# A change to a kernel

A Trainium2 kernel in Tile. Each change is traced through the code before it is run; then its result is given, and at the end why.

## The reference

~~~python
import math
import jax, jax.numpy as jnp
from jax import lax
import numpy as np
D_MODEL = 1024
BATCH = 1
SEQ = 512
DEPTH = 2
N_MIXERS = 2
N_HEADS = 16
HEAD_DIM = D_MODEL // N_HEADS
Q_BLOCK = 128
SSM_GROUP = 16
N_GROUPS = D_MODEL // SSM_GROUP
STATE = 64
D_FF = ((8 * D_MODEL // 3 + 127) // 128) * 128
CONV_W = 3
N_ATTN = (DEPTH + 1) // 2
N_SSM = DEPTH // 2
EPS = 1e-6
DT_MIN = 1e-3
DT_MAX = 1e-1
kernel_name = "hybrid_stickbreak_s5_convffn_adaln"
def rms_norm(x, g):
    xf = x.astype(jnp.float32)
    y = xf * lax.rsqrt(jnp.mean(xf * xf, axis=-1, keepdims=True) + EPS)
    return (y * g.astype(jnp.float32)).astype(x.dtype)
def modulate(h, shift, scale):
    return h * (1 + scale[:, None, :]) + shift[:, None, :]
def stick_breaking_attention(h, w_qkv, w_o):
    b, s, d = h.shape
    q, k, v = jnp.split(h @ w_qkv, 3, axis=-1)
    to_heads = lambda t: t.reshape(b, s, N_HEADS, HEAD_DIM).transpose(0, 2, 1, 3)
    q, k, v = to_heads(q), to_heads(k), to_heads(v)
    kf = k.astype(jnp.float32)
    vf = v.astype(jnp.float32)
    n_blk = s // Q_BLOCK
    qb = q.reshape(b, N_HEADS, n_blk, Q_BLOCK, HEAD_DIM).transpose(2, 0, 1, 3, 4)
    key_pos = jnp.arange(s)
    scale = HEAD_DIM ** -0.5
    def block(args):
        q_blk, blk_idx = args
        q_pos = blk_idx * Q_BLOCK + jnp.arange(Q_BLOCK)
        z = jnp.einsum('bhqd,bhkd->bhqk', q_blk.astype(jnp.float32), kf) * scale
        mask = key_pos[None, :] < q_pos[:, None]
        log_beta = jax.nn.log_sigmoid(z)
        log_1mb = jnp.where(mask, jax.nn.log_sigmoid(-z), 0.0)
        suffix = lax.cumsum(log_1mb, axis=3, reverse=True) - log_1mb
        w = jnp.where(mask, jnp.exp(log_beta + suffix), 0.0)
        o = jnp.einsum('bhqk,bhkd->bhqd', w, vf)
        return o.astype(h.dtype)
    o = lax.map(block, (qb, jnp.arange(n_blk)))
    o = o.transpose(1, 0, 3, 2, 4).reshape(b, s, d)
    return o @ w_o
def s5_ssm(h, w_in, a_re, a_im, log_dt, b_re, b_im, c_re, c_im, d_skip, w_glu, b_glu, w_o):
    b, s, d = h.shape
    u = h @ w_in
    uf = u.astype(jnp.float32)
    ug = uf.reshape(b, s, N_GROUPS, SSM_GROUP)
    lam = lax.complex(a_re.astype(jnp.float32), a_im.astype(jnp.float32))
    dt = jnp.exp(log_dt.astype(jnp.float32))[:, None]
    lam_bar = jnp.exp(lam * dt)
    b_mat = lax.complex(b_re.astype(jnp.float32), b_im.astype(jnp.float32))
    b_bar = ((lam_bar - 1) / lam)[..., None] * b_mat
    bu = jnp.einsum('gph,bsgh->bsgp', b_bar, ug.astype(jnp.complex64))
    a_seq = jnp.broadcast_to(lam_bar, (1, s, N_GROUPS, STATE))
    def combine(e1, e2):
        a1, x1 = e1
        a2, x2 = e2
        return a2 * a1, a2 * x1 + x2
    _, states = lax.associative_scan(combine, (a_seq, bu), axis=1)
    c_mat = lax.complex(c_re.astype(jnp.float32), c_im.astype(jnp.float32))
    y = jnp.einsum('ghp,bsgp->bsgh', c_mat, states).real.reshape(b, s, d)
    y = (y + d_skip.astype(jnp.float32) * uf).astype(h.dtype)
    z = jax.nn.gelu(y)
    g = z * jax.nn.sigmoid(z @ w_glu + b_glu)
    return g @ w_o
def conv_ffn(h, w_up, conv_w, conv_b, w_down):
    up = h @ w_up
    up = lax.conv_general_dilated(
        up, conv_w[:, None, :], window_strides=(1,), padding=[(CONV_W - 1, 0)],
        dimension_numbers=('NWC', 'WIO', 'NWC'), feature_group_count=2 * D_FF) + conv_b
    gate, val = jnp.split(up, 2, axis=-1)
    return (jax.nn.silu(gate) * val) @ w_down
def setup_inputs(seed: int = 0) -> dict:
    key = jax.random.key(seed)
    ks = iter(jax.random.split(key, 40))
    nrm = lambda shape, std: jax.random.normal(next(ks), shape, jnp.float32) * std
    D, G, P, H, F = D_MODEL, N_GROUPS, STATE, SSM_GROUP, D_FF
    n_idx = jnp.arange(P, dtype=jnp.float32)
    inp = {}
    inp["x"] = nrm((BATCH, SEQ, D), 1.0)
    inp["c"] = nrm((BATCH, D), 1.0)
    inp["norm_mix"] = 1.0 + nrm((DEPTH, D), 0.02)
    inp["norm_ffn"] = 1.0 + nrm((DEPTH, D), 0.02)
    inp["w_mod"] = nrm((DEPTH, D, 6 * D), 0.5 * D ** -0.5)
    inp["b_mod"] = nrm((DEPTH, 6 * D), 0.02)
    inp["w_qkv"] = nrm((N_ATTN, D, 3 * D), D ** -0.5)
    inp["w_o_attn"] = nrm((N_ATTN, D, D), D ** -0.5)
    inp["w_in_ssm"] = nrm((N_SSM, D, D), D ** -0.5)
    inp["a_re"] = -0.5 + nrm((N_SSM, G, P), 0.01)
    inp["a_im"] = math.pi * n_idx + nrm((N_SSM, G, P), 0.01)
    inp["log_dt"] = jax.random.uniform(next(ks), (N_SSM, G), jnp.float32,
                                       math.log(DT_MIN), math.log(DT_MAX))
    inp["b_re"] = nrm((N_SSM, G, P, H), (2 * H) ** -0.5)
    inp["b_im"] = nrm((N_SSM, G, P, H), (2 * H) ** -0.5)
    inp["c_re"] = nrm((N_SSM, G, H, P), (2 * P) ** -0.5 * 4.0)
    inp["c_im"] = nrm((N_SSM, G, H, P), (2 * P) ** -0.5 * 4.0)
    inp["d_skip"] = nrm((N_SSM, D), 1.0)
    inp["w_glu"] = nrm((N_SSM, D, D), D ** -0.5)
    inp["b_glu"] = nrm((N_SSM, D), 0.02)
    inp["w_o_ssm"] = nrm((N_SSM, D, D), D ** -0.5)
    inp["w_up"] = nrm((DEPTH, D, 2 * F), D ** -0.5)
    inp["conv_w"] = nrm((DEPTH, CONV_W, 2 * F), CONV_W ** -0.5)
    inp["conv_b"] = nrm((DEPTH, 2 * F), 0.02)
    inp["w_down"] = nrm((DEPTH, F, D), F ** -0.5)
    inp["norm_out"] = 1.0 + nrm((D,), 0.02)
    inp["w_fin"] = nrm((D, 2 * D), 0.5 * D ** -0.5)
    inp["b_fin"] = nrm((2 * D,), 0.02)
    return inp
def reference(x, c, norm_mix, norm_ffn, w_mod, b_mod, w_qkv, w_o_attn, w_in_ssm,
              a_re, a_im, log_dt, b_re, b_im, c_re, c_im, d_skip, w_glu, b_glu, w_o_ssm,
              w_up, conv_w, conv_b, w_down, norm_out, w_fin, b_fin):
    c_act = jax.nn.silu(c)
    for i in range(DEPTH):
        mod = c_act @ w_mod[i] + b_mod[i]
        sh1, sc1, g1, sh2, sc2, g2 = jnp.split(mod, 6, axis=-1)
        h = modulate(rms_norm(x, norm_mix[i]), sh1, sc1)
        j = i // N_MIXERS
        if i % N_MIXERS == 0:
            y = stick_breaking_attention(h, w_qkv[j], w_o_attn[j])
        else:
            y = s5_ssm(h, w_in_ssm[j], a_re[j], a_im[j], log_dt[j], b_re[j], b_im[j],
                       c_re[j], c_im[j], d_skip[j], w_glu[j], b_glu[j], w_o_ssm[j])
        x = x + g1[:, None, :] * y
        h = modulate(rms_norm(x, norm_ffn[i]), sh2, sc2)
        x = x + g2[:, None, :] * conv_ffn(h, w_up[i], conv_w[i], conv_b[i], w_down[i])
    fin = c_act @ w_fin + b_fin
    sh, sc = jnp.split(fin, 2, axis=-1)
    return modulate(rms_norm(x, norm_out), sh, sc)
_drawn_inputs = setup_inputs
def setup_inputs(seed=0):
    import zlib
    import numpy as np
    out = dict(_drawn_inputs(seed))
    spreads = {}
    factors = {'norm_mix': 8.0,
     'norm_ffn': 7.087,
     'a_re': 64.0,
     'b_im': 2.688,
     'c_im': 2.677,
     'b_glu': 64.0,
     'conv_b': 7.45,
     'norm_out': 8.333,
     'b_re': 2.978,
     'c_re': 2.949,
     'b_fin': 2.902}
    for name, (base, spread) in spreads.items():
        noise = np.random.default_rng([zlib.crc32(name.encode()), seed]).standard_normal(out[name].shape)
        drawn = base * np.exp(spread * noise) if base else spread * noise
        out[name] = __import__('jax').numpy.asarray(drawn.astype(out[name].dtype))
    for name, factor in factors.items():
        out[name] = (out[name] * factor).astype(out[name].dtype)
    return out
~~~

## The kernel

This version passes the check below. Parts that the changes do not touch are left out, as marked.

~~~python
import math
from contextlib import ExitStack
import concourse.bass as bass
import concourse.tile as tile
from concourse import mybir
F32 = mybir.dt.float32
F32R = mybir.dt.float32r
BF16 = mybir.dt.bfloat16
I32 = mybir.dt.int32
AF = mybir.ActivationFunctionType
ALU = mybir.AluOpType
PSUM = bass.MemoryType.PSUM
DRAM = bass.MemoryType.DRAM
P = 128
T = 512
D = 1024
KD = D // P
F = 2816
NF = F // P
NH = 16
HD = 64
NG = 64
NPAIR = NG // 2
CH = 8
NC = T // CH
EPS = 1e-6
# ... lines 27 to 37 left out
def trunk(tc, I, out, tap=lambda *a: None):
    with ExitStack() as ctx:
        _trunk(ctx, tc, I, out, tap)
def _trunk(ctx, tc, I, out, tap):
    nc = tc.nc
    V, S, G, PE, SP = nc.vector, nc.scalar, nc.gpsimd, nc.tensor, nc.sync
    def pool(name, bufs=1, **kw):
# ... lines 45 to 49 left out
    np_ = pool("np")
    mm = pool("mm", 6, space=PSUM)
    aux = pool("aux", 2, space=PSUM)
    dram = pool("dram", space=DRAM)
    def bank(p=None, name="ps"):
        p = p or mm
        return p.tile([P, 512], F32, tag="b", name=name)
    x = [xp.tile([P, T], F32, tag=f"x{k}", name=f"x{k}") for k in range(KD)]
    small = cp.tile([P, NSMALL], F32, tag="small", name="small")
    consts = cp.tile([P, 272], F32, tag="consts", name="consts")
    gctx = ExitStack()
# ... lines 61 to 71 stand in the diff
    ones = cp.tile([P, P], F32, tag="ones", name="ones")
    V.memset(ones, 1.0)
    epst = cp.tile([P, 1], F32, tag="epst", name="epst")
    V.memset(epst, EPS)
    identb = cp.tile([P, P], BF16, tag="identb", name="identb")
    maskb = cp.tile([P, P], BF16, tag="maskb", name="maskb")
    V.tensor_copy(identb, ident)
    V.tensor_copy(maskb, maskf)
    S.activation(cact, cact, AF.Silu)
# ... lines 81 to 83 left out
    def load_w(src, n=D, l_eng=None, name="w"):
        raw = wp.tile([P, D], F32, tag="wraw", bufs=3, name=name + "_r")
        wh = wp.tile([P, D], F32R, tag="wH", bufs=NW, name=name + "_h")
        wl = wp.tile([P, D], F32R, tag="wL", bufs=NW, name=name + "_l")
        SP.dma_start(raw[:, :n], src)
        S.activation(wh[:, :n], raw[:, :n], AF.Copy)
        (l_eng or V).tensor_tensor(wl[:, :n], raw[:, :n], wh[:, :n].bitcast(F32), ALU.subtract)
        return wh, wl
    def mm3(ps, lhs, rhs, start, stop):
        (ah, al), (bh, bl) = lhs, rhs
        PE.matmul(ps, ah, bh, start=start, stop=False)
        PE.matmul(ps, ah, bl, start=False, stop=False)
        PE.matmul(ps, al, bh, start=False, stop=stop)
    def wk(w, k):
        return w[0][:, k * P:(k + 1) * P], w[1][:, k * P:(k + 1) * P]
# ... lines 99 to 108 stand in the diff
    def mcol(l, v, j):
        return l * 48 + v * 8 + j
    bgq = []
    for l, v in [(0, 2), (0, 3), (0, 4), (0, 5)] + [(1, v) for v in range(6)] + [(2, 0), (2, 1)]:
        for j in range(KD):
            bgq.append((mcol(l, v, j), None))
        bgq.append((None, mcol(l, v, 0)))
    def bg(n):
        while n > 0 and bgq:
            c, f = bgq.pop(0)
            if c is None:
                gemv_fin(f)
            else:
                gemv_step(c)
                n -= 1
        if bgq and bgq[0][0] is None:
            gemv_fin(bgq.pop(0)[1])
    def scale_of(name, l, base):
        a = cp.tile([P, KD], F32, tag=f"A{name}{l}", name=f"A{name}{l}")
        V.scalar_tensor_tensor(a, mod[:, base:base + KD], 1.0, sm(name, l * KD), ALU.add, ALU.mult)
        return a
    HALF = (slice(0, T // 2), slice(T // 2, T))
    FULL = slice(0, T)
    def new_acc():
        return np_.tile([P, T], F32, tag="acc", bufs=1, name="acc")
    def acc_sq(acc, k, cr=FULL):
# ... lines 135 to 203 stand in the diff
            w = load_w(wsrc(mt), n=n, name=f"{nm}{mt}")
            ps = bank(name=f"{nm}{mt}")
            run(ps, w, FULL)
# ... lines 207 to 220 stand in the diff
            fp = fc.enter_context(tc.tile_pool(name=f"ffn{l}", bufs=1, reuse_waits="tile"))
            def up_w(i, s):
                r = (l * 2 * NF + 2 * i + s) * P
                return load_w(I["w_up"][r:r + P, :], name=f"up{l}_{i}_{s}"), bank(name=f"up{l}_{i}_{s}")
            def conv(i, s, ps):
                mt = s * NF + i
                ca = fp.tile([P, T], F32, tag=f"ca{s}", bufs=2, name=f"ca{s}")
                cw = _OFF["conv_w"] + l * 3 * 2 * NF + mt
                cb = _OFF["conv_b"] + l * 2 * NF + mt
# ... lines 230 to 234 left out
            def glu(i, j, cg, cv):
# ... lines 236 to 240 left out
                S.activation(gh, m, AF.Copy)
                V.tensor_tensor(gl, m, gh.bitcast(F32), ALU.subtract)
                return gh, gl
            i0 = 0
            step = None
            for gi, gn in enumerate((8, 8, 6)):
                gs = []
                i = i0
                if gi == 0:
# ... lines 250 to 256 stand in the diff
                        gs.append(glu(q, q, *(conv(q, s, hd[2 * q + s][3]) for s in range(2))))
                    i = 2
                    step = prep(fc) if prep else (lambda: None)
                for i in range(i, i0 + gn):
                    av = []
                    for s in range(2):
                        w, ps = up_w(i, s)
                        for k in range(KD):
                            mm3(ps, wk(w, k), (h[0][k], h[1][k]), k == 0, k == KD - 1)
                        av.append(conv(i, s, ps))
                    gs.append(glu(i, i - i0, *av))
                    bg(3)
                    step()
# ... lines 270 to 297 stand in the diff
                    mm3(vb[i], (h[0][k][:, tt * P:(tt + 1) * P], h[1][k][:, tt * P:(tt + 1) * P]),
                        (w[0][:, nb * 512:(nb + 1) * 512], w[1][:, nb * 512:(nb + 1) * 512]), k == 0, k == KD - 1)
            vn = ap.tile([P, 4, D], F32, tag="vn", name="vn")
            for i in range(8):
                nb, tt = divmod(i, 4)
                dst = vn[:, tt, nb * 512:(nb + 1) * 512]
                if i % 2:
                    V.tensor_copy(dst, vb[i])
                else:
                    S.activation(dst, vb[i], AF.Copy)
            tap("vn", vn)
            scale = HD ** -0.5
            oT = [None] * 8
# ... lines 311 to 317 stand in the diff
                    t = ap.tile([P, T], F32, tag=nm, bufs=2, name=f"{nm}T{pr}")
                    if s:
                        V.tensor_copy(t, ps)
                    else:
                        S.activation(t, ps, AF.Copy)
                    r.append(t)
                return r
            def att(pr, qT, kT):
                w = [[None] * 4 for _ in range(2)]
                for i in range(4):
                    n = (i + 1) * P
                    zs = []
                    for h2 in range(2):
                        r = slice(h2 * HD, (h2 + 1) * HD)
                        z = bank(aux, f"z{pr}_{i}_{h2}")
                        PE.matmul(z[:, :n], qT[r, i * P:(i + 1) * P], kT[r, :n], start=True, stop=False)
                        zs.append(z)
# ... lines 335 to 342 stand in the diff
                        V.tensor_tensor_scan(om[:, :n][:, ::-1], om[:, :n][:, ::-1], om[:, :n][:, ::-1], 1.0, ALU.mult, ALU.bypass)
                        G.tensor_tensor(be[:, :n], be[:, :n], om[:, 1:n + 1], ALU.mult)
                        w[h2][i] = be
                wT = [[None] * 3 for _ in range(2)]
                for gi, js in enumerate(((0,), (1,), (2, 3))):
                    for h2 in range(2):
                        pt = bank(name=f"t{pr}_{h2}_{gi}")
# ... lines 350 to 361 left out
                for j in range(4):
                    for h2 in range(2):
                        src = wT[h2][min(j, 2)]
                        src = src[:, 256:384] if j == 3 else src[:, :T - j * P]
                        hd = (2 * pr + h2) * HD
                        PE.matmul(po[h2 * HD:(h2 + 1) * HD, j * P:], vn[:, j, hd:hd + HD], src, start=j == 0, stop=j == 3)
                o = ap.tile([P, T], F32, tag=f"o{pr}", name=f"oT{pr}")
                S.activation(o, po, AF.Copy)
                tap(f"o{pr}", o)
                oT[pr] = o
            qk = proj(0)
            for pr in range(8):
# ... lines 374 to 390 stand in the diff
        E = G
        def v32(tag, n=NPAIR, dt=F32, bufs=1):
            return pp.tile([P, n], dt, tag=tag, bufs=bufs, name=tag)
        def expo(dst, src, tg):
            xx, k, r, p = (v32(f"e{q}") for q in range(4))
            ki = v32("eki", dt=I32)
            MAGIC = 12582912.0
            V.tensor_scalar(xx, src, -87.0, 88.0, ALU.max, ALU.min)
            V.tensor_scalar(k, xx, 1.4426950408889634, MAGIC, ALU.mult, ALU.add)
# ... lines 400 to 409 left out
        def gen():
# ... lines 411 to 432 left out
            def cmul(orr, oi, ar, ai, br, bi, t1, t2, e=E):
                e.tensor_tensor(t1, ar, br, ALU.mult)
                e.tensor_tensor(t2, ai, bi, ALU.mult)
                e.tensor_tensor(orr, t1, t2, ALU.subtract)
                e.tensor_tensor(t1, ar, bi, ALU.mult)
                e.tensor_tensor(t2, ai, br, ALU.mult)
                e.tensor_tensor(oi, t1, t2, ALU.add)
            pw = pp.tile([P, 2, 9, NPAIR], F32, tag="pw", name="pw")
# ... lines 441 to 448 left out
            def sq(d, sr, si_):
# ... lines 450 to 475 left out
            pt_ = tc1.enter_context(tc.tile_pool(name="prept", bufs=1, reuse_waits="tile"))
            HP = NPAIR // 2
            for hb in range(2):
                ps_ = slice(hb * HP, (hb + 1) * HP)
                tb = pt_.tile([P, 2, HP, NC], F32, tag="tb", name="tb")
                tt = pt_.tile([P, 2, HP, 32], F32, tag="tt", name="tt")
# ... lines 482 to 494 left out
                E.tensor_scalar(ns, tb[:, 1], -1.0, 0.0, ALU.mult, ALU.add)
                put(2, ns)
                rho = pt_.tile([P, HP, NC], F32, tag="rho", name="rho")
                E.memset(rho[:, :, 0:1], 0.0)
                E.tensor_copy(rho[:, :, 1:], mag[:, ps_].rearrange("p (q o) -> p q o", o=1).to_broadcast([P, HP, NC - 1]))
                put(3, rho)
                yield
# ... lines 502 to 509 stand in the diff
                for q, nm in enumerate(("b_re", "b_im", "c_re", "c_im")):
                    SP.dma_start(bc[:, q, :, :].rearrange("p a b -> p (a b)"), I[nm][:, bi * 64:(bi + 1) * 64])
                def br(ap, n):
                    return ap.rearrange("p (q o) -> p q o", o=1).to_broadcast([P, 4, n])
                bb = pb.tile([P, 2, 4, 16], F32, tag="bb", bufs=2, name="bb")
                t1 = pb.tile([P, 4 * 144], F32, tag="t1", name="t1")
                t2 = pb.tile([P, 4 * 144], F32, tag="t2", name="t2")
# ... lines 517 to 535 stand in the diff
                    return v.rearrange("p q (a o) -> p q a o", o=1).to_broadcast([P, 4, 9, 16])
                def cv(ri):
                    return bc[:, 2 + ri].rearrange("p q (o h) -> p q o h", o=1).to_broadcast([P, 4, 9, 16])
                E.tensor_tensor(v4(t1, 9), cv(0), cpv(0), ALU.mult)
                E.tensor_tensor(v4(t2, 9), cv(1), cpv(1), ALU.mult)
                E.tensor_tensor(cl[:, 0], v4(t1, 9), v4(t2, 9), ALU.subtract)
                E.tensor_tensor(v4(t1, 9), cv(0), cpv(1), ALU.mult)
                E.tensor_tensor(v4(t2, 9), cv(1), cpv(0), ALU.mult)
                E.tensor_tensor(v4(t1, 9), v4(t1, 9), v4(t2, 9), ALU.add)
                E.tensor_scalar(cl[:, 1], v4(t1, 9), -1.0, 0.0, ALU.mult, ALU.add)
                SP.dma_start(sC[bi].rearrange("p r n -> p (r n)"), cl.rearrange("p r q a h -> p (r q a h)"))
                yield
                bt = pb.tile([P, 2, 512], F32, tag="bt", name="bt")
# ... lines 549 to 555 stand in the diff
                bd = pb.tile([P, 2, 4, 32], F32, tag="bd", name="bd")
                E.memset(bd, 0.0)
                for g2 in range(2):
                    rr = slice(g2 * 64, g2 * 64 + 64)
                    E.tensor_copy(bd[rr, :, :, g2 * 16:g2 * 16 + 16], bb[rr])
                pk = bank(aux, f"pk{bi}")
# ... lines 562 to 597 stand in the diff
                    d["B"] = sp.tile([P, 2, 512], F32, tag="pB", bufs=2, name="pB")
                    d["R"] = sp.tile([P, 4, 256], F32, tag="pR", bufs=2, name="pR")
                    d["T"] = sp.tile([P, 8, P], F32, tag="pT", bufs=2, name="pT")
# ... lines 601 to 617 stand in the diff
                    for q in range(4):
                        for ri in range(2):
                            for g2 in range(2):
                                PE.matmul(pv[g2 * 64:g2 * 64 + 64, ri * 256 + q * 64:ri * 256 + q * 64 + 64],
                                          d["B"][:, ri, q * P + g2 * 64:q * P + g2 * 64 + 64], u[:, 2 * q + g2, :], start=True, stop=True)
                    R = d["R"]
                    v2 = pv.rearrange("p (r n) -> p r n", r=2)
                    cosb = R[:, 0:1, :].to_broadcast([P, 2, 256])
                    def tmp(tag):
                        return sp.tile([P, 2, 256], F32, tag=tag, name=tag)
# ... lines 628 to 641 left out
                def st_out(bi):
# ... lines 643 to 645 left out
                    for q in range(4):
                        for g2 in range(2):
                            rr = slice(g2 * 64, g2 * 64 + 64)
                            PE.matmul(py[rr, q * P:(q + 1) * P], u[:, 2 * q + g2, :], d["T"][:, 2 * q + g2, :], start=q == 0, stop=False)
                    for ri in range(2):
                        for q in range(4):
                            for g2 in range(2):
                                rr = slice(g2 * 64, g2 * 64 + 64)
                                PE.matmul(py[rr, q * P:(q + 1) * P], st[rr, ri, q, :], d["C"][rr, ri, q, 16:144], start=False, stop=ri == 1 and q == 3)
                    yn = d["yn"] = sp.tile([P, 8, 4, 16], F32, tag="yn", bufs=2, name="yn")
                    S.activation(yn.rearrange("p i q h -> p q i h"), py.rearrange("p (q i h) -> p q i h", q=4, i=8), AF.Copy)
                def st_tr(bi):
                    yn = blk[bi]["yn"]
                    pz = bank(aux, f"pz{bi}")
                    for i in range(8):
                        for g2 in range(2):
                            rr = slice(g2 * 64, g2 * 64 + 64)
# ... lines 663 to 678 stand in the diff
                    if 0 <= s_ - 1 < 8:
                        st_out(s_ - 1)
                    if s_ + 1 < 8:
                        st_load(s_ + 1)
                    if 0 <= s_ - 2 < 8:
# ... lines 684 to 697 stand in the diff
                def zsplit(k):
                    S.activation(zh[0][k], zf[k], AF.Copy)
                    V.tensor_tensor(zh[1][k], zf[k], zh[0][k].bitcast(F32), ALU.subtract)
                def glu_k(k):
                    for mt in range(4):
                        mm3(gb[mt], wk(gw[mt], k), (zh[0][k], zh[1][k]), k == 0, k == KD - 1)
# ... lines 704 to 713 left out
            gz = []
            for mt in range(KD):
                if mt < 4:
                    ps = gb[mt]
                else:
                    w = load_w(I["w_glu"][mt * P:(mt + 1) * P, :], name=f"wgl{mt}")
                    ps = bank(name=f"glu{mt}")
                    for k in range(KD):
                        mm3(ps, wk(w, k), (zh[0][k], zh[1][k]), k == 0, k == KD - 1)
                sg = gp.tile([P, T], F32, tag="sg", bufs=2, name="sgl")
                S.activation(sg, ps, AF.Sigmoid, bias=sm("b_glu", mt, 1))
                V.tensor_tensor(sg, sg, zf[mt], ALU.mult)
                gh = gp.tile([P, T], F32R, tag=f"gzH{mt}", name=f"gzH{mt}")
                gl = gp.tile([P, T], F32R, tag=f"gzL{mt}", name=f"gzL{mt}")
                S.activation(gh, sg, AF.Copy)
# ... lines 729 to 761 stand in the diff
    def pack(w):
        k, m = w.shape
        return w.reshape(k // P, P, m // P, P).transpose(2, 1, 0, 3).reshape(m, k)
    def vec(v):
        return v.reshape(-1, P).T
    def pairs(v):
        return v.reshape(NPAIR, 2 * 64).T
    def pairs16(v):
        return v.reshape(NPAIR, P, 16).transpose(1, 0, 2).reshape(P, NPAIR * 16)
    i = {k: np.asarray(v) for k, v in i.items()}
    g = np.arange(D).reshape(8, 4, 2, 16)
    perm = g.transpose(0, 2, 1, 3).reshape(D)
# ... lines 774 to 815 left out
def kernel(**inputs):
    import numpy as np
    import concourse.bacc as bacc
    from concourse.bass_utils import run_bass_kernel_spmd
    arrays = {f"in_{k}_dram": v for k, v in _layout(inputs).items()}
    nc = bacc.Bacc("TRN2", target_bir_lowering=False, num_devices=1)
# ... lines 822 to 828 stand in the diff
    return np.ascontiguousarray(o.T).reshape(1, T, D)
~~~

## The check

Each version is built for the chip and then run in the instruction-level simulator with its race detector on. The run must end, and the outputs must be finite and agree with the reference within bounds. A version can fail by a data race, a semaphore race, a deadlock, NaN or inf, wrong values, a read of memory that it has not written, or a refusal by the build. The simulator fills memory that was never written with NaN and refuses most reads of bytes that still belong to an earlier tile. Tile gives a tile its slot at its first write; tiles of one tag take their slots in the order in which the code first writes them, while other ready work may be reordered; a deadlock over slots is found when the kernel is built.

## Change 1, to the kernel above

~~~diff
--- before.py
+++ after.py
@@ -61,11 +61,11 @@
     gvp = gctx.enter_context(tc.tile_pool(name="gemv", bufs=1, side="right"))
     cact = gvp.tile([P, D], F32, tag="cact", name="cact")
     junk = gvp.tile([P, D], BF16, tag="junk", name="junk")
+    SP.dma_start(cact, I["c"].to_broadcast([P, D]))
     for k in range(KD):
         SP.dma_start(x[k], I["xT"][k * P:(k + 1) * P, :])
-    SP.dma_start(cact, I["c"].to_broadcast([P, D]))
+    SP.dma_start(consts, I["consts"])
     SP.dma_start(small, I["small"])
-    SP.dma_start(consts, I["consts"])
     ident = consts[:, 0:128]
     maskf = consts[:, 128:256]
     delta = consts[:, 256:272]
@@ -99,10 +99,12 @@
     raw = cp.tile([P, 112], F32, tag="modraw", name="modraw")
     mod = cp.tile([P, 112], F32, tag="mod", name="mod")
     G.memset(raw, 0.0)
-    def gemv_step(col):
+    def gemv_step(col, pinned=True):
         w = gvp.tile([P, D], F32, tag="wg", bufs=2, name=f"wg{col}")
         SP.dma_start(w, I["w_modT"][col * P:(col + 1) * P, :])
-        V.scalar_tensor_tensor(junk, w, 1.0, cact, ALU.mult, ALU.mult, accum_out=raw[:, col:col + 1])
+        ins = V.scalar_tensor_tensor(junk, w, 1.0, cact, ALU.mult, ALU.mult, accum_out=raw[:, col:col + 1])
+        if pinned:
+            tc.keep_in_program_order(ins)
     def gemv_fin(col, n=KD):
         b = sm("b_mod", col, n) if col < 96 else sm("b_fin", col - 96, n)
         V.tensor_tensor(mod[:, col:col + n], raw[:, col:col + n], b, ALU.add)
@@ -135,69 +137,62 @@
         if k == 0:
             S.activation(acc[:, cr], x[0][:, cr], AF.Square)
         else:
-            sq = np_.tile([P, T], F32, tag="sq", bufs=1, name="sq")
+            sq = np_.tile([P, T], F32, tag="sq", bufs=2, name="sq")
             S.activation(sq[:, cr], x[k][:, cr], AF.Square)
             V.tensor_tensor(acc[:, cr], acc[:, cr], sq[:, cr], ALU.add)
-    def rstd_bcast(acc, ranges):
-        ps = bank(aux, "stat")
-        psb = bank(aux, "rbc")
-        dg = np_.tile([P, T], F32, tag="dg", bufs=1, name="dg")
-        for cr in ranges:
-            t0, t1 = cr.start // P, cr.stop // P
-            for i in range(t0, t1):
-                PE.matmul(ps[:, i:i + 1], acc[:, i * P:(i + 1) * P], ones[:, 0:1], start=True, stop=True)
-            v, sd, y, t = (np_.tile([P, 4], F32, tag=g, bufs=2, name=g)[:, :t1 - t0] for g in ("nv", "nsd", "ny", "ntm"))
-            S.activation(sd, ps[:, t0:t1], AF.Sqrt, bias=epst, scale=1.0 / D)
-            V.tensor_scalar(v, ps[:, t0:t1], 1.0 / D, EPS, ALU.mult, ALU.add)
-            V.reciprocal(y, sd)
-            V.tensor_tensor(t, y, y, ALU.mult)
-            V.scalar_tensor_tensor(t, v, -0.5, t, ALU.mult, ALU.mult)
-            V.scalar_tensor_tensor(y, t, 1.5, y, ALU.add, ALU.mult)
-            for i in range(t0, t1):
-                V.tensor_scalar(dg[:, i * P:(i + 1) * P], ident, y[:, i - t0:i - t0 + 1], None, ALU.mult)
-            PE.matmul(psb[:, cr], ones, dg[:, cr], start=True, stop=True)
-        return psb
+    def rstd_new(acc):
+        return dict(acc=acc, ps=bank(aux, "stat"), dg=np_.tile([P, T], F32, tag="dg", bufs=1, name="dg"), bc={})
+    def rstd_part(R, cr, pl):
+        t0, t1 = cr.start // P, cr.stop // P
+        ps, dg = R["ps"], R["dg"]
+        for i in range(t0, t1):
+            PE.matmul(ps[:, i:i + 1], R["acc"][:, i * P:(i + 1) * P], ones[:, 0:1], start=True, stop=True)
+        v, sd, y, t = (np_.tile([P, 4], F32, tag=g, bufs=2, name=g)[:, :t1 - t0] for g in ("nv", "nsd", "ny", "ntm"))
+        S.activation(sd, ps[:, t0:t1], AF.Sqrt, bias=epst, scale=1.0 / D)
+        V.tensor_scalar(v, ps[:, t0:t1], 1.0 / D, EPS, ALU.mult, ALU.add)
+        V.reciprocal(y, sd)
+        V.tensor_tensor(t, y, y, ALU.mult)
+        V.scalar_tensor_tensor(t, v, -0.5, t, ALU.mult, ALU.mult)
+        V.scalar_tensor_tensor(y, t, 1.5, y, ALU.add, ALU.mult)
+        for i in range(t0, t1):
+            V.tensor_scalar(dg[:, i * P:(i + 1) * P], ident, y[:, i - t0:i - t0 + 1], None, ALU.mult)
+        bc = bank(pl, "rbc")
+        PE.matmul(bc[:, cr], ones, dg[:, cr], start=True, stop=True)
+        R["bc"][cr.start] = bc
     def new_h():
         hh = [hp_.tile([P, T], F32R, tag=f"hH{k}", name=f"hH{k}") for k in range(KD)]
         hl = [hp_.tile([P, T], F32R, tag=f"hL{k}", name=f"hL{k}") for k in range(KD)]
         return hh, hl
-    def norm_tile(h, k, psb, a, b, cr=FULL, perm=False):
+    pin = {}
+    def norm_tile(h, k, bc, a, b, cr=FULL, perm=False):
         n = cr.stop - cr.start
         t = np_.tile([P, T], F32, tag="nt1", bufs=2, name="nt1")[:, :n]
         u = np_.tile([P, T], F32, tag="nt2", bufs=1, name="nt2")[:, :n]
-        V.tensor_tensor(t, x[k][:, cr], psb[:, cr], ALU.mult)
-        hh, hl = h[0][k], h[1][k]
-        src, hf = t, hh.bitcast(F32)
+        V.tensor_tensor(t, x[k][:, cr], bc[:, cr], ALU.mult)
+        hh, hl = h[0][k][:, cr], h[1][k][:, cr]
+        hf = hh.bitcast(F32)
+        src = t
         if perm:
-            cc = slice(cr.start // CH, cr.stop // CH)
-            hh, hl, hf = (q.rearrange("p (j c) -> p j c", j=CH)[:, :, cc] for q in (hh, hl, hf))
-            src, u = t.rearrange("p (c j) -> p j c", j=CH), u.rearrange("p (j c) -> p j c", j=CH)
-        else:
-            hh, hl, hf = hh[:, cr], hl[:, cr], hf[:, cr]
+            hh, hl, hf, u = (q.rearrange("p (j c) -> p j c", j=CH) for q in (hh, hl, hf, u))
+            src = t.rearrange("p (c j) -> p j c", j=CH)
         S.activation(hh, src, AF.Identity, bias=b[:, k:k + 1], scale=a[:, k:k + 1])
-        G.tensor_scalar(u, src, a[:, k:k + 1], b[:, k:k + 1], ALU.mult, ALU.add)
+        pin["pool"] = G.tensor_scalar(u, src, a[:, k:k + 1], b[:, k:k + 1], ALU.mult, ALU.add)
         V.tensor_tensor(hl, u, hf, ALU.subtract)
     def resid(mt, ps, gate, cr, acc2, perm):
-        xs, pv = x[mt][:, cr], ps[:, cr]
-        if perm:
-            xs = xs.rearrange("p (c j) -> p j c", j=CH)
-            pv = pv.rearrange("p (j c) -> p j c", j=CH)
-        V.scalar_tensor_tensor(xs, pv, gate, xs, ALU.mult, ALU.add)
+        for c in ((cr,) if cr != FULL or not perm else HALF):
+            xs, pv = x[mt][:, c], ps[:, c]
+            if perm:
+                xs = xs.rearrange("p (c j) -> p j c", j=CH)
+                pv = pv.rearrange("p (j c) -> p j c", j=CH)
+            V.scalar_tensor_tensor(xs, pv, gate, xs, ALU.mult, ALU.add)
         if acc2 is not None:
             acc_sq(acc2, mt, cr)
-    def out_proj(wsrc, rhs, gcol, acc2, nm, tail=2, perm=False, n=D, after=lambda: None):
+    def out_proj(wsrc, rhs, gcol, acc2, nm, tail=3, perm=False, n=D, after=lambda: None):
         nk = len(rhs)
         whole = KD - (tail if acc2 is not None else 0)
-        def sl(ap, cr):
-            if not perm or cr == FULL:
-                return ap[:, cr]
-            return ap.rearrange("p (j c) -> p j c", j=CH)[:, :, cr.start // CH:cr.stop // CH]
         def run(ps, w, cr):
-            o = ps[:, cr]
-            if perm and cr != FULL:
-                o = o.rearrange("p (j c) -> p j c", j=CH)
             for k in range(nk):
-                mm3(o, wk(w, k), (sl(rhs[k][0], cr), sl(rhs[k][1], cr)), k == 0, k == nk - 1)
+                mm3(ps[:, cr], wk(w, k), (rhs[k][0][:, cr], rhs[k][1][:, cr]), k == 0, k == nk - 1)
         def gate(mt):
             return mod[:, gcol + mt:gcol + mt + 1]
         for mt in range(whole):
@@ -207,14 +202,18 @@
             resid(mt, ps, gate(mt), FULL, acc2, perm)
             after()
         ws = [(mt, load_w(wsrc(mt), n=n, name=f"{nm}{mt}"), bank(name=f"{nm}{mt}")) for mt in range(whole, KD)]
+        if acc2 is None:
+            return None
+        R = rstd_new(acc2)
         for cr in HALF:
             for mt, w, ps in ws:
                 run(ps, w, cr)
                 resid(mt, ps, gate(mt), cr, acc2, perm)
-    def ffn(l, acc, prep=None):
+            rstd_part(R, cr, mm if cr.start else aux)
+        return R
+    def ffn(l, R, prep=None):
         b = mod[:, mcol(l, 3, 0):mcol(l, 3, 0) + KD]
         a = scale_of("norm_ffn", l, mcol(l, 4, 0))
-        psb = rstd_bcast(acc, HALF)
         h = new_h()
         acc2 = new_acc()
         with ExitStack() as fc:
@@ -250,7 +249,7 @@
                     hd = [(q, s) + up_w(q, s) for q in range(2) for s in range(2)]
                     for cr in HALF:
                         for k in range(KD):
-                            norm_tile(h, k, psb, a, b, cr)
+                            norm_tile(h, k, R["bc"][cr.start], a, b, cr)
                             for _, _, w, ps in hd:
                                 mm3(ps[:, cr], wk(w, k), (h[0][k][:, cr], h[1][k][:, cr]), k == 0, k == KD - 1)
                     for q in range(2):
@@ -270,28 +269,30 @@
                 def after():
                     bg(1)
                     step()
-                out_proj(lambda mt: I["w_down"][(l * KD + mt) * P:(l * KD + mt + 1) * P, i0 * P:(i0 + gn) * P], gs, mcol(l, 5, 0),
+                R2 = out_proj(lambda mt: I["w_down"][(l * KD + mt) * P:(l * KD + mt + 1) * P, i0 * P:(i0 + gn) * P], gs, mcol(l, 5, 0),
                          acc2 if gi == 2 else None, f"dn{l}_{gi}_", tail=3, n=gn * P, after=after)
                 i0 += gn
             while step():
                 pass
-        return acc2
+        return R2
     def attention(acc):
         with ExitStack() as ac:
             ap = ac.enter_context(tc.tile_pool(name="attn", bufs=1, reuse_waits="tile"))
-            psb = rstd_bcast(acc, (FULL,))
-            rb = np_.tile([P, T], F32, tag="sq", bufs=1, name="rb")
+            R = rstd_new(acc)
+            rstd_part(R, FULL, aux)
+            psb = R["bc"][0]
+            rb = np_.tile([P, T], F32, tag="sq", bufs=2, name="rb")
             S.activation(rb, psb, AF.Copy)
             h = new_h()
             a = cp.tile([P, KD], F32, tag="Amix0", name="Amix0")
             vb = [bank(mm if i < 6 else aux, f"v{i}") for i in range(8)]
             for k in range(KD):
-                gemv_step(mcol(0, 1, k))
-                gemv_step(mcol(0, 0, k))
+                gemv_step(mcol(0, 1, k), False)
+                gemv_step(mcol(0, 0, k), False)
                 gemv_fin(mcol(0, 1, k), 1)
                 gemv_fin(mcol(0, 0, k), 1)
                 V.scalar_tensor_tensor(a[:, k:k + 1], mod[:, mcol(0, 1, k):mcol(0, 1, k) + 1], 1.0, sm("norm_mix", k, 1), ALU.add, ALU.mult)
-                norm_tile(h, k, rb, a, mod[:, 0:KD])
+                norm_tile(h, k, rb if k else psb, a, mod[:, 0:KD])
                 w = load_w(I["w_v"][k * P:(k + 1) * P, :], name=f"wv{k}", l_eng=G)
                 for i in range(8):
                     nb, tt = divmod(i, 4)
@@ -311,7 +312,7 @@
             def proj(pr):
                 r = []
                 for s, nm in enumerate("qk"):
-                    w = load_w(I["w_qk"][(2 * pr + s) * P:(2 * pr + s + 1) * P, :], name=f"w{nm}{pr}")
+                    w = load_w(I["w_qk"][(2 * pr + s) * P:(2 * pr + s + 1) * P, :], name=f"w{nm}{pr}", l_eng=G if s else V)
                     ps = bank(name=f"{nm}{pr}")
                     for k in range(KD):
                         mm3(ps, wk(w, k), (h[0][k], h[1][k]), k == 0, k == KD - 1)
@@ -335,8 +336,8 @@
                     for h2 in range(2):
                         PE.matmul(zs[h2][:, i * P:n], identb, maskb, start=False, stop=True)
                     for h2 in range(2):
-                        be = ap.tile([P, T], F32, tag="be", bufs=6, name="be")
-                        om = ap.tile([P, T + 1], F32, tag="om", bufs=2, name="om")
+                        be = ap.tile([P, T], F32, tag="be", bufs=8, name="be")
+                        om = ap.tile([P, T + 1], F32, tag="om", bufs=4, name="om")
                         S.activation(be[:, :n], zs[h2][:, :n], AF.Sigmoid, scale=scale)
                         S.activation(om[:, :n], zs[h2][:, :n], AF.Sigmoid, scale=-scale)
                         G.memset(om[:, n:n + 1], 1.0)
@@ -374,17 +375,17 @@
                 nxt = proj(pr + 1) if pr < 7 else None
                 att(pr, *qk)
                 qk = nxt
-                bg(4)
+                bg(3)
             oh, ol = new_h()
             for k in range(KD):
                 S.activation(oh[k], oT[k], AF.Copy)
                 V.tensor_tensor(ol[k], oT[k], oh[k].bitcast(F32), ALU.subtract)
             acc2 = new_acc()
-            out_proj(lambda mt: I["w_oa"][mt * P:(mt + 1) * P, :], list(zip(oh, ol)), mcol(0, 2, 0), acc2, "wo")
-        return acc2
+            R = out_proj(lambda mt: I["w_oa"][mt * P:(mt + 1) * P, :], list(zip(oh, ol)), mcol(0, 2, 0), acc2, "wo")
+        return R
     sB = dram.tile([8, P, 2, 512], F32, tag="sB", name="sB")
     sC = dram.tile([8, P, 2, 4 * 144], F32, tag="sC", name="sC")
-    sT = dram.tile([8, 2, 8, 16, 4, P], F32, tag="sT", name="sT")
+    sT = dram.tile([8, P, 8, P], F32, tag="sT", name="sT")
     sR = dram.tile([8, P, 4, 256], F32, tag="sR", name="sR")
     def ssm_prep(fc):
         pp = fc.enter_context(tc.tile_pool(name="prep", bufs=1, reuse_waits="tile"))
@@ -502,8 +503,12 @@
             tc1.close()
             tc2 = ExitStack()
             pb = tc2.enter_context(tc.tile_pool(name="prepb", bufs=1, reuse_waits="tile"))
-            kza = pb.tile([P, 8, 112 + P], F32, tag="kz", name="kz")
+            kza = pb.tile([P, 2, 112 + P], F32, tag="kz", name="kz")
             E.memset(kza[:, :, :112], 0.0)
+            pwb = pp.tile([P, 2, NPAIR, 8], F32, tag="pwb", name="pwb")
+            for ri in range(2):
+                for j in range(8):
+                    E.tensor_copy(pwb[:, ri, :, (j % 4) * 2 + j // 4], pw[:, ri, 7 - j, :])
             for bi in range(8):
                 qs = slice(bi * 4, bi * 4 + 4)
                 bc = pb.tile([P, 4, 4, 16], F32, tag="bc", bufs=1, name="bc")
@@ -517,19 +522,15 @@
                 def v3(t, n):
                     return t[:, :4 * n].rearrange("p (q o) -> p q o", q=4)
                 cmul(bb[:, 0], bb[:, 1], bc[:, 0], bc[:, 1], br(fr[:, qs], 16), br(fi[:, qs], 16), v3(t1, 16), v3(t2, 16))
-                bl = pb.tile([P, 2, 4, 2, 16, 4], F32, tag="bl", name="bl")
+                bl = pb.tile([P, 2, 4, 8, 16], F32, tag="bl", name="bl")
                 cl = pb.tile([P, 2, 4, 9, 16], F32, tag="cl", name="cl")
                 def v4(t, a):
                     return t[:, :4 * a * 16].rearrange("p (q a h) -> p q a h", q=4, a=a)
-                def v5(t):
-                    return t[:, :256].rearrange("p (q h a) -> p q h a", q=4, a=4)
-                for jp in range(2):
-                    def pv(ri):
-                        v = pw[:, ri, :, qs].rearrange("p a q -> p q a")[:, :, (1 - jp):8 - jp:2][:, :, ::-1]
-                        return v.rearrange("p q (o a) -> p q o a", o=1).to_broadcast([P, 4, 16, 4])
-                    def bv(ri):
-                        return bb[:, ri].rearrange("p q (h o) -> p q h o", o=1).to_broadcast([P, 4, 16, 4])
-                    cmul(bl[:, 0, :, jp], bl[:, 1, :, jp], bv(0), bv(1), pv(0), pv(1), v5(t1), v5(t2))
+                def pv(ri):
+                    return pwb[:, ri, qs, :].rearrange("p q (a o) -> p q a o", o=1).to_broadcast([P, 4, 8, 16])
+                def bv(ri):
+                    return bb[:, ri].rearrange("p q (o h) -> p q o h", o=1).to_broadcast([P, 4, 8, 16])
+                cmul(bl[:, 0], bl[:, 1], bv(0), bv(1), pv(0), pv(1), v4(t1, 8), v4(t2, 8))
                 yield
                 def cpv(ri):
                     v = pw[:, ri, :, qs].rearrange("p a q -> p q a")
@@ -549,7 +550,7 @@
                 for ri in range(2):
                     pt = bank(aux, f"pt{bi}_{ri}")
                     for q in range(4):
-                        PE.transpose(pt[:, q * P:(q + 1) * P], bl[:, ri, q].rearrange("p a h b -> p (a h b)"), ident)
+                        PE.transpose(pt[:, q * P:(q + 1) * P], bl[:, ri, q].rearrange("p a h -> p (a h)"), ident)
                     S.activation(bt[:, ri, :], pt, AF.Copy)
                 SP.dma_start(sB[bi].rearrange("p r n -> p (r n)"), bt.rearrange("p r n -> p (r n)"))
                 yield
@@ -562,36 +563,34 @@
                 for ri in range(2):
                     for q in range(4):
                         PE.matmul(pk[q * 32:(q + 1) * 32, :P], bd[:, ri, q, :], cl[:, ri, q, 0:8, :].rearrange("p a h -> p (a h)"), start=ri == 0, stop=ri == 1)
-                kz = kza[:, bi, :]
+                kz = kza[:, bi % 2, :]
                 S.activation(kz[:, 112:], pk[:, :P], AF.Copy)
                 V.scalar_tensor_tensor(kz[:, 112:128], delta, sm("d_skip", bi, 1), kz[:, 112:128], ALU.mult, ALU.add)
+                for j in range(8):
+                    r0 = ((j % 4) * 2 + j // 4) * 16
+                    SP.dma_start(sT[bi, r0:r0 + 16, :, :].rearrange("h g c -> g h c"), kz[:, 112 - 16 * j:240 - 16 * j])
                 yield
-            for j in range(8):
-                SP.dma_start(sT[:, j % 2, :, :, j // 2, :].rearrange("b g h c -> (g h) b c"), kza[:, :, 112 - 16 * j:240 - 16 * j])
             tc2.close()
         g = gen()
         def step():
             try:
-                next(g)
+                with tc.issue_after(pin["pool"].ins):
+                    next(g)
                 return True
             except StopIteration:
                 return False
         return step
-    def ssm(acc):
+    def ssm(R):
         b = mod[:, mcol(1, 0, 0):mcol(1, 0, 0) + KD]
         a = scale_of("norm_mix", 1, mcol(1, 1, 0))
-        psb = rstd_bcast(acc, HALF)
         h = new_h()
-        for cr in HALF:
-            for k in range(KD):
-                norm_tile(h, k, psb, a, b, cr, perm=True)
         with ExitStack() as zc:
             zp = zc.enter_context(tc.tile_pool(name="ssz", bufs=1, reuse_waits="tile"))
             zf = [zp.tile([P, T], F32, tag=f"z{k}", name=f"z{k}") for k in range(KD)]
             gl_w = []
             with ExitStack() as sc:
                 sp = sc.enter_context(tc.tile_pool(name="ssm", bufs=1, reuse_waits="tile"))
-                ua = sp.tile([P, NG, 16, 4], F32, tag="ua", name="ua")
+                ua = sp.tile([P, 2, NG, 2, 16], F32, tag="ua", name="ua")
                 blk = [dict() for _ in range(8)]
                 def st_load(bi):
                     d = blk[bi]
@@ -601,17 +600,17 @@
                     d["C"] = sp.tile([P, 2, 4, 144], F32, tag="pC", bufs=2, name="pC")
                     SP.dma_start(d["B"].rearrange("p r n -> p (r n)"), sB[bi].rearrange("p r n -> p (r n)"))
                     SP.dma_start(d["R"].rearrange("p r n -> p (r n)"), sR[bi].rearrange("p r n -> p (r n)"))
-                    for jp in range(2):
-                        SP.dma_start(d["T"][jp * 64:jp * 64 + 64], sT[bi, jp].rearrange("g h a c -> (h a) g c"))
+                    SP.dma_start(d["T"].rearrange("p r n -> p (r n)"), sT[bi].rearrange("p r n -> p (r n)"))
                     SP.dma_start(d["C"].rearrange("p r q n -> p (r q n)"), sC[bi].rearrange("p r n -> p (r n)"))
                 def st_in(bi):
                     d = blk[bi]
                     pu = bank(aux, f"pu{bi}")
                     for gi in range(8):
-                        for jp in range(2):
-                            rr = slice(jp * 64, jp * 64 + 64)
-                            g = bi * 8 + gi
-                            PE.matmul(pu[rr, gi * 64:gi * 64 + 64], ua[rr, g].rearrange("p a h -> p (a h)"), ident[rr, jp * 64:jp * 64 + 64], start=True, stop=True)
+                        for hf in range(2):
+                            for jl in range(4):
+                                rr = slice(jl * 32, jl * 32 + 32)
+                                PE.matmul(pu[rr, gi * 64 + hf * 32:gi * 64 + hf * 32 + 32], ua[rr, hf, bi * 8 + gi].rearrange("p a h -> p (a h)"),
+                                          ident[rr, jl * 32:jl * 32 + 32], start=True, stop=True)
                     u = d["u"] = sp.tile([P, 8, NC], F32, tag="u", bufs=2, name="u")
                     S.activation(u.rearrange("p g c -> p (g c)"), pu, AF.Copy)
                     pv = bank(name=f"pv{bi}")
@@ -663,16 +662,16 @@
                             PE.matmul(pz[rr, i * 64:i * 64 + 64], yn[rr, i].rearrange("p q h -> p (q h)"), ident[rr, g2 * 64:g2 * 64 + 64], start=True, stop=True)
                     S.activation(zf[bi], pz, AF.Gelu_apprx_tanh)
                     tap(f"z{bi}", zf[bi])
-                def u_chunk(nb, kp, ub):
-                    w = load_w(I["w_in"][(nb * 4 + kp) * P:(nb * 4 + kp + 1) * P, :], name=f"win{nb}_{kp}")
-                    for k2 in range(2):
-                        k = kp * 2 + k2
-                        wr = (w[0][:, k2 * 512:(k2 + 1) * 512], w[1][:, k2 * 512:(k2 + 1) * 512])
-                        for tt in range(4):
-                            mm3(ub[tt], (h[0][k][:, tt * P:(tt + 1) * P], h[1][k][:, tt * P:(tt + 1) * P]), wr, k == 0, k == KD - 1)
-                def u_evac(nb, ub):
-                    for tt in range(4):
-                        S.activation(ua[:, nb * 32:(nb + 1) * 32, :, tt], ub[tt].rearrange("p (g h) -> p g h", h=16), AF.Copy)
+                def u_w(nb, kp):
+                    return load_w(I["w_in"][(nb * 4 + kp) * P:(nb * 4 + kp + 1) * P, :], name=f"win{nb}_{kp}")
+                def u_mm(w, k, ub, tts):
+                    k2 = k % 2
+                    wr = (w[0][:, k2 * 512:(k2 + 1) * 512], w[1][:, k2 * 512:(k2 + 1) * 512])
+                    for tt in tts:
+                        mm3(ub[tt], (h[0][k][:, tt * P:(tt + 1) * P], h[1][k][:, tt * P:(tt + 1) * P]), wr, k == 0, k == KD - 1)
+                def u_evac(nb, ub, tts):
+                    for tt in tts:
+                        S.activation(ua[:, tt // 2, nb * 32:(nb + 1) * 32, tt % 2, :], ub[tt].rearrange("p (g h) -> p g h", h=16), AF.Copy)
                 def stage(s_):
                     if s_ < 8:
                         st_in(s_)
@@ -684,14 +683,20 @@
                         st_tr(s_ - 2)
                 st_load(0)
                 ub = [bank(name=f"u0_{tt}") for tt in range(4)]
-                for kp in range(4):
-                    u_chunk(0, kp, ub)
-                u_evac(0, ub)
+                ws = [u_w(0, kp) for kp in range(4)]
+                for hf, cr in enumerate(HALF):
+                    tts = (2 * hf, 2 * hf + 1)
+                    for k in range(KD):
+                        norm_tile(h, k, R["bc"][cr.start], a, b, cr, perm=True)
+                        u_mm(ws[k // 2], k, ub, tts)
+                    u_evac(0, ub, tts)
                 ub = [bank(name=f"u1_{tt}") for tt in range(4)]
                 for kp in range(4):
-                    u_chunk(1, kp, ub)
+                    w = u_w(1, kp)
+                    for k in (2 * kp, 2 * kp + 1):
+                        u_mm(w, k, ub, range(4))
                     stage(kp)
-                u_evac(1, ub)
+                u_evac(1, ub, range(4))
                 zh = new_h()
                 gw = [load_w(I["w_glu"][mt * P:(mt + 1) * P, :], name=f"wgl{mt}") for mt in range(4)]
                 gb = [bank(name=f"glu{mt}") for mt in range(4)]
@@ -729,33 +734,35 @@
                 V.tensor_tensor(gl, sg, gh.bitcast(F32), ALU.subtract)
                 gz.append((gh, gl))
             acc2 = new_acc()
-            out_proj(lambda mt: I["w_os"][mt * P:(mt + 1) * P, :], gz, mcol(1, 2, 0), acc2, "wos", perm=True)
-        return acc2
+            R = out_proj(lambda mt: I["w_os"][mt * P:(mt + 1) * P, :], gz, mcol(1, 2, 0), acc2, "wos", perm=True)
+        return R
     acc = new_acc()
     for k in range(KD):
         acc_sq(acc, k)
-    acc = attention(acc)
+    R = attention(acc)
     for k in range(KD):
         tap(f"x1_{k}", x[k])
-    acc = ffn(0, acc, prep=ssm_prep)
+    R = ffn(0, R, prep=ssm_prep)
     for k in range(KD):
         tap(f"x2_{k}", x[k])
     bg(1000)
     gctx.close()
-    acc = ssm(acc)
+    R = ssm(R)
     for k in range(KD):
         tap(f"x3_{k}", x[k])
-    acc = ffn(1, acc)
+    R = ffn(1, R)
     a = scale_of("norm_out", 0, mcol(2, 1, 0))
     b = mod[:, mcol(2, 0, 0):mcol(2, 0, 0) + KD]
-    psb = rstd_bcast(acc, HALF)
     with tc.tile_pool(name="fin", bufs=1, reuse_waits="tile") as op:
         for cr in HALF:
             for k in range(KD):
-                t = op.tile([P, T // 2], F32, tag="t", bufs=3, name="ft")
-                o = op.tile([P, T // 2], F32, tag="o", bufs=4, name="fo")
-                V.tensor_tensor(t, x[k][:, cr], psb[:, cr], ALU.mult)
-                S.activation(o, t, AF.Identity, bias=b[:, k:k + 1], scale=a[:, k:k + 1])
+                t = op.tile([P, T // 2], F32, tag="t", bufs=4, name="ft")
+                o = op.tile([P, T // 2], F32, tag="o", bufs=16, name="fo")
+                V.tensor_tensor(t, x[k][:, cr], R["bc"][cr.start][:, cr], ALU.mult)
+                if k % 2:
+                    G.tensor_scalar(o, t, a[:, k:k + 1], b[:, k:k + 1], ALU.mult, ALU.add)
+                else:
+                    S.activation(o, t, AF.Identity, bias=b[:, k:k + 1], scale=a[:, k:k + 1])
                 SP.dma_start(out[k * P:(k + 1) * P, cr], o)
 def _layout(i):
     import numpy as np
@@ -822,7 +829,7 @@
     aps = {k: nc.dram_tensor(f"in_{k}_dram", arrays[f"in_{k}_dram"].shape, F32, kind="ExternalInput").ap()
            for k in (n[3:-5] for n in arrays)}
     out = nc.dram_tensor("out_0_dram", (D, T), F32, kind="ExternalOutput").ap()
-    with tile.TileContext(nc) as tc:
+    with tile.TileContext(nc, schedule_with_timeline_sim=True) as tc:
         trunk(tc, aps, out)
     r = run_bass_kernel_spmd(nc, [arrays], core_ids=[0])
     o = r.results[0]["out_0_dram"]
~~~

### Trace

1. The hunks in order.
 - Prologue: the `cact` and `consts` loads move ahead on SP.
 - `gemv_step`: gains `pinned` and a `tc.keep_in_program_order(ins)` call.
 - Norm: tag `sq` goes to 2 buffers. `rstd_bcast` becomes `rstd_new` and `rstd_part`, with a `stat` bank in `aux`, `rbc` banks in `aux` or `mm`, and tag `dg`.
 - `norm_tile`: the `perm` view is now made inside one column range.
 - `resid` and `out_proj`: a perm residual goes by halves, and matmul slices become plain `[:, cr]`.
 - `ffn` and `attention`: `R` is passed on. Tag `be` goes to 8 buffers, `om` to 4. `w_k`'s low part goes to G.
 - `ssm_prep`: `sT` is `[8, P, 8, P]`, `kza` has 2 rows, `pwb` is new, `bl` is `[P,2,4,8,16]`, there are eight `sT` DMAs per block, and `issue_after` is used.
 - `ssm`: `ua` is `[P,2,NG,2,16]`, `pu` is built from 32-row matmuls, and `d["T"]` is one DMA.
 - Final: tag `t` has 4 buffers, `o` has 16, and odd `k` goes to G. The scheduler gets a flag.

2. Prologue. `cact` is read by `S.activation(cact, cact, AF.Silu)`, which follows its load. `ident` and `maskf` are slices of `consts`, loaded before `V.tensor_copy(identb, ident)`. Every read still comes after its write in program order, so Tile draws those edges.

3. PSUM around `rstd_part`. Does a bank wait on itself? In `out_proj` with a tail of 3, `ws` takes three `mm` banks. `stat` takes one `aux` bank, the first `rbc` the other, and the second `rbc` (`cr.start` = 256) a fourth `mm` bank. `ffn` then opens four `hd` banks in `mm`, so 4 + 1 = 5 of 6 are held. The `aux` banks are wanted again only by `step()`, after the norm loops. In `ssm`, `ub` takes 4 and `rbc` 1. `pu0` comes in `stage(0)`, after both halves are normalised, when `stat` and the first `rbc` have had their last reads. In `attention`, `vb[6]` and `vb[7]` are first written at k=0, after `rb` and `norm_tile(h, 0, psb, ...)` have been emitted. No cycle appears.

4. `acc` and `dg`. Half 0 squares columns 0:256 for mt = 5, 6, 7, and the `ones` matmuls of half 0 read `acc[:, 0:256]`. mt 0 to 4 squared FULL beforehand. Half 1 does the same for 256:512. `dg[:, cr]` is written by two 128-column `tensor_scalar`s per half before `ones` reads it. `psb[:, cr]` is read only in the range written. This closes.

5. Head of the SSM, by hand. With `cr` = 256:512, t is viewed `(c j) -> j c` with c = 32, and `hh[:, cr]` as `(j c)`. Token (32·hf + c)·8 + j lands at column hf·256 + j·32 + c. The 128-column tile is tt = 2·hf + j//4, at row (j%4)·32 + c. `u_evac` writes `ua[:, tt // 2, g, tt % 2, :]`, which is hf and j//4. `st_in` takes rows jl·32 to jl·32+31, M = 2·16 = 32, against a 32×32 identity block. It writes `pu[jl*32 + a*16 + h, gi*64 + hf*32 + c]`. Columns are thus natural chunks 0..63, and rows are ((j%4)·2 + j//4)·16 + h.

6. Are four row tiles into one bank legal? Row tile jl writes only partitions of quadrant jl. The Trainium skill (PSUM) reports the collision measured for two row tiles in the same bank × quadrant, while its quoted tiling guide warns about the whole bank. The 64-row code already had two row tiles in one bank, in separate quadrants, so the form is not new in kind. Each matmul has `start=True`, and nothing accumulates. A small risk is left.

7. Does the row order agree with B and T? `pwb` index (j%4)·2 + j//4 holds `pw[7-j]`: j=0 → slot 0, power 7; j=4 → slot 1, power 3; j=7 → slot 7, power 0. `bl` is transposed with rows a·16 + h, the same order. `v4(t1, 8)` takes 512 of 576 columns. `r0` is 0, 32, 64, 96, 16, 48, 80, 112 for j = 0..7, all distinct. The `kz` slice starts at 112 − 16j, giving lag i − j. Input rows therefore agree.

8. The `sT` DMA has a destination view `[8,16,128]` against a source `[128,128]`. Both hold 16384 elements in the same order, since partition = g·16 + h. Whether the builder takes unlike shapes is not stated; the verdict does not rest on it. `kza[:, bi % 2]` is rewritten two blocks later, a tracked write-after-read within one tile. Columns 0:112 of both rows are zeroed once and never overwritten.

9. Tail of the SSM. Which column order does z have? `st_out` gives `py` rows g2·64 + c, with c the `u` column, natural 0..63. `st_tr` writes `pz[rr, i * 64:i * 64 + 64]`, so column = i·64 + c over all 64 chunks. Then `S.activation(zf[bi], pz, AF.Gelu_apprx_tanh)` copies straight through. The order is full `(j c)` with c = 64, unchanged by the diff.

10. What does the new residual expect? For perm and FULL it loops `for c in ... HALF`, with `pv = ps[:, c]` viewed `(j c)` at j=8, hence c = 32. Half 0 is read as column j·32 + c. Column 0 is token 0 in both orders. Column 32 is read as j=1, c=0, token 1; `zf` put i=0, c=32 there, which is token 256. Column 64 is read as j=2, c=0, token 2; it holds i=1, c=0, token 1. Column 511 is token 511 in both.

11. Could anything between reorder columns? The `gz` code multiplies `sg` by `zf[mt]` columnwise, and `zsplit` and `glu_k` are columnwise. The new `run` uses `ps[:, cr]` and `rhs[k][0][:, cr]`, also columnwise; the removed `sl` had picked `[:, :, c-half]` from the full `(j c)` order. `w_os` mixes features only. Lines 704 to 713 are left out, but the printed `S.activation(zf[bi], pz, ...)` fixes the order of `zf`, and those lines are unaltered and served a full-order consumer. The SSM output is therefore added to the wrong tokens in nearly every column, for all eight mt.

12. Remaining places. `pin["pool"]` is set by `norm_tile` before the first `step()`. `be` and `om` only gain slots. The final `G.tensor_scalar` works SBUF to SBUF, legal for GpSimd. `fo` reaches 16 KiB per partition with earlier pools closed.

13. Weighing. The token mismatch is certain on every schedule, finite and large: the layer's mixer output is permuted before the second FFN. Build refusals (the `sT` shapes, the new builder calls) and the row tiles are only possible. The run should finish and its comparison with the reference fail.

Verdict before the run: it gives wrong values (chance of passing: 4 in 100).

### Result

The version gave wrong values.

~~~text
output 0 (1, 512, 1024): relative error 1.293e-01 (under 2e-2 is asked for); farthest at (0, 461, 396): -34.095863342285156 for -20.735614776611328
~~~

## Trying a fix

Steps 9 to 11 found it. The farthest miss, token 461 (j = 5, chunk 57) of feature 396, is read by `resid` at column 256 + 5·32 + 25 = 441. `zf` holds i = 6, chunk 57 there, which is token 462. Output 0's 1.293e-01 fits permuted tokens.

~~~diff
--- before.py
+++ after.py
@@ -661,5 +661,5 @@
                             rr = slice(g2 * 64, g2 * 64 + 64)
                             PE.matmul(pz[rr, i * 64:i * 64 + 64], yn[rr, i].rearrange("p q h -> p (q h)"), ident[rr, g2 * 64:g2 * 64 + 64], start=True, stop=True)
-                    S.activation(zf[bi], pz, AF.Gelu_apprx_tanh)
+                    S.activation(zf[bi].rearrange("p (f i c) -> p i f c", f=2, i=8), pz.rearrange("p (i f c) -> p i f c", i=8, f=2), AF.Gelu_apprx_tanh)
                     tap(f"z{bi}", zf[bi])
                 def u_w(nb, kp):
~~~

The source column i·64 + f·32 + c now lands at f·256 + i·32 + c, the order in which `resid` and the half slices of `run` read. All 512 columns are still written once, and the printed GLU code works column by column. Both views have three free dimensions, as the `yn` copy beside them has. The left-out lines 704 to 713 are likely columnwise too. A second numerical fault could have been hidden, but the head's row order agrees when recounted. Chance of passing: 93 in 100.

The patched version passed the check.

The run confirms that writing `zf` in half order makes the outputs agree; the patched version was not run on a chip. The patch cures the fault and gives up no part of the change. Another place to mend is the reader: c-slices in `run` and `resid`, which would give up the plain `[:, cr]` slices. That lines 704 to 713 are columnwise was the forecast's guess. No run tested the other hunks alone.

## Why change 1 failed

The rule comes from the code: the writer and the reader of a buffer must share one column order. Column i·64 + f·32 + c equals f·256 + i·32 + c only for f = 0 with i = 0 and f = 1 with i = 7, so 64 of 512 columns were right. Before the change, `sl` took c-slices of the full order. A chip would compute the same wrong sums, since this is plain addressing; not run.

The trace in hindsight. Steps 9 to 11 decided it: the order written by `st_tr`, the order read by `resid`, and the columnwise path between. Recounted, columns 32, 64 and 511 are as stated.

Step 3 has one false clause: "The `aux` banks are wanted again only by `step()`". In `ffn`, the `out_proj` call with `gi == 2` also takes two of them, through `rstd_new` and `rstd_part(R, cr, mm if cr.start else aux)`. No cycle follows.

Step 11 used left-out lines 704 to 713 only as unaltered. The patched version settles for the build and the simulator the open doubts on the unlike `sT` DMA shapes, the new builder calls and the 32-row tiles in one bank. On a chip those row tiles remain not run.

To carry over. When a change replaces a permuted column order by one made per half, list every writer and reader of that order, and compute the token of a column such as 32 at each, including stages that the diff does not touch.
